# A change to a kernel

A Trainium2 kernel in raw Bass. Each change is traced through the code before it is run; then its result is given, and at the end why.

## The inputs

From the reference program:

~~~python
D_MODEL = 1024
BATCH = 1
SEQ = 512
DEPTH = 2
GRID_W = 64
CTX_LEN = 256
N_MIXERS = 3
BLOCK = 128
ROPE_BASE = 10000.0
RMS_EPS = 1e-6
N_MOD = 6
A_HEADS = 8
A_KV_HEADS = 2
A_GROUP = A_HEADS // A_KV_HEADS
A_HEAD_DIM = D_MODEL // A_HEADS
A_WINDOW = 128
A_SCALE = A_HEAD_DIM ** -0.5
A_QKV = (A_HEADS + 2 * A_KV_HEADS) * A_HEAD_DIM
B_WIDTH = D_MODEL
B_BLOCKS = 4
B_BLOCK_W = B_WIDTH // B_BLOCKS
B_CONV_W = 4
B_CONV_PAD_L = (B_CONV_W - 1) // 2
B_LRU_C = 8.0
C_HEADS = 8
C_NOPE = 128
C_ROPE = 64
C_VDIM = 128
C_Q_RANK = D_MODEL // 2
C_KV_RANK = D_MODEL // 4
C_SCALE = (C_NOPE + C_ROPE) ** -0.5
C_IN = C_Q_RANK + C_KV_RANK + C_ROPE
FFN_HIDDEN = ((8 * D_MODEL + 3 * 256 - 1) // (3 * 256)) * 256
kernel_name = 'hybrid_dit_swa_rglru_mla_interleaved'
~~~

The reference program's inputs, by name, type and shape:

~~~text
x: float32 [1, 512, 1024]
c: float32 [1, 1024]
ctx: float32 [1, 256, 1024]
c_ctx: float32 [1024]
ada_w: float32 [2, 1024, 6144]
ada_b: float32 [2, 6144]
norm_g: float32 [2, 4, 1024]
ffn_w_gu: float32 [2, 1024, 5632]
ffn_w_down: float32 [2, 2816, 1024]
a_w_qkv: float32 [1, 1024, 1536]
a_sinks: float32 [1, 8]
a_w_o: float32 [1, 1024, 1024]
b_w_in: float32 [1, 1024, 2048]
b_conv_w: float32 [1, 4, 1024]
b_conv_b: float32 [1, 1024]
b_lam: float32 [1, 2, 1024]
b_w_a: float32 [1, 2, 4, 256, 256]
b_b_a: float32 [1, 2, 1024]
b_w_x: float32 [1, 2, 4, 256, 256]
b_b_x: float32 [1, 2, 1024]
b_w_out: float32 [1, 1024, 1024]
c_w_in: float32 [0, 1024, 832]
c_g_q: float32 [0, 512]
c_g_kv: float32 [0, 256]
c_w_uq: float32 [0, 512, 1536]
c_w_ukv: float32 [0, 256, 2048]
c_w_out: float32 [0, 1024, 1024]
~~~

## The kernel

This version passes the check below. Parts that the changes do not touch are left out, as marked.

~~~python
from contextlib import ExitStack
import numpy as np
import concourse.bass as bass
from concourse import mybir
F = mybir.dt.float32
R = mybir.dt.float32r
ALU = mybir.AluOpType
ACT = mybir.ActivationFunctionType
AX = mybir.AxisListType.X
P = 128
D = 1024
KT = D // P
SEQ, CTX = 512, 256
TOK = CTX + SEQ
TT = TOK // P
CT = CTX // P
HID = 2816
HT = HID // P
HEADS, KVH, GROUP = 8, 2, 4
SCALE = float(P) ** -0.5
EPS = 1e-6
CH = 1024
RING = 3
HALF = 512
NEG = -1.0e30
GRID_W, ROPE_BASE = 64, 10000.0
NBLK = 4
C_G, C_CW, C_CB, C_LAM, C_BA, C_BX, NCOL = 0, 32, 64, 72, 88, 104, 120
# ... lines 29 to 35 stand in the diff
        order.append((("qkv", j), 1))
        order += [(("ada", a), 4) for a in QKV_ADA.get(j, ())]
    order += [(("ada", a), 4) for a in UNIT_ADA.values()]
    for j in range(8):
        order.append((("o", j), 1))
# ... lines 41 to 48 stand in the diff
    at, n = {}, 0
    for key, count in order:
        at[key] = n
        n += count
    return order, at, n
ORDER, AT, CHUNKS = plan()
def landed_table():
    count, got = [0] * RING, []
    for key, number in ORDER:
# ... lines 58 to 63 left out
NORMS = [(0, 0, range(0, TT)), (0, 1, range(0, TT)), (1, 0, range(0, TT)), (1, 1, range(CT, TT))]
UPDATES = [(0, 0, range(0, TT)), (0, 1, range(0, TT)), (1, 0, range(CT, TT)), (1, 1, range(CT, TT))]
NORM_ROW0 = [0, 6, 12, 18]
# ... lines 67 to 77 left out
for _, _, _, w0, nw in UNITS:
    kts = list(range(CT)) + list(range(w0, w0 + nw))
    GRPS.append([kts[k:k + 2] for k in range(0, len(kts), 2)])
# ... lines 81 to 87 stand in the diff
    with ExitStack() as st:
# ... lines 89 to 92 left out
        hi = sb("hT_hi", [P, KT, TOK], R)
        lo = sb("hT_lo", [P, KT, TOK], R)
        raw = sb("w_raw", [P, RING, CH])
        whi = sb("w_hi", [P, RING, CH], R)
        wlo = sb("w_lo", [P, RING, CH], R)
        ident = sb("ident", [P, P])
# ... lines 99 to 102 left out
        stage = sb("stage_rows", [NCOL, P])
        stage_c = sb("stage_c", [16, P])
        cols = sb("cols", [P, NCOL])
        mod = sb("mod_cols", [P, 2, 4, KT, 2])
        modrow = sb("mod_rows", [5, 2, HALF])
        stat = sb("stat", [P, 3, TT])
# ... lines 109 to 119 left out
        K = 1024
# ... lines 121 to 127 left out
        hrow = ar("h_rows", 24 * K, [P, TT, D])
# ... lines 129 to 132 left out
        V = ar("V", 30 * K, [P, TT, 2 * P])
# ... lines 134 to 138 left out
        S = ar("scores", 36 * K, [P, SR, 2, 5 * P])
        PT = ar("probsT", 56 * K, [P, PR, HALF])
# ... lines 141 to 154 left out
        ps = st.enter_context(nc.psum_tensor("ps", [P, 8, HALF], F))
        raw_landed = [sem(f"raw_landed{i}") for i in range(RING)]
        x_landed = [sem(f"x_landed{i}") for i in range(TT)]
# ... lines 158 to 161 left out
        w_hi, w_lo, w_used = sem("w_hi_ready"), sem("w_lo_ready"), sem("w_used")
        zeroed, start_tr, silu_done, s4_done, cols_done = (
            sem("zeroed"), sem("start_tr"), sem("silu_done"), sem("s4_done"), sem("cols_done"))
        sp_act, sp_dve = sem("sp_act"), sem("sp_dve")
        row_moved, ada_out, ada_done, ada_step = sem("row_moved"), sem("ada_out"), sem("ada_done"), sem("ada_step")
        n_ssq, n_mean, n_rstd, n_row = sem("n_ssq"), sem("n_mean"), sem("n_rstd"), sem("n_row")
        n_tr, n_hi, n_tmp, n_lo = sem("n_tr"), sem("n_hi"), sem("n_tmp"), sem("n_lo")
        u_ssq, u_mean, u_rstd, u_scaled, x_even, x_odd = (
            sem("u_ssq"), sem("u_mean"), sem("u_rstd"), sem("u_scaled"), sem("x_even_added"), sem("x_odd_added"))
        qkv_moved, rope_mul, rope_done, qk_tr, qk_moved = (
            sem("qkv_moved"), sem("rope_mul"), sem("rope_done"), sem("qk_tr"), sem("qk_moved"))
# ... lines 173 to 176 left out
        y_moved = sem("y_moved")
        silu_r, prod_r, ahi_r, alo_r, down_mm, down_add = [], [], [], [], [], []
# ... lines 179 to 185 left out
        in_act, conv, u_hi, u_lo = sem("in_act"), sem("conv"), sem("u_hi"), sem("u_lo")
        bd_mm, sig, decay_exp, tanh_r, a_sq, iu_r, v_r, sqrt_r, b_r, scan_r, h_r, z_r, z_hi, z_lo = (
            sem("bd_mm"), sem("sigmoid"), sem("decay_exp"), sem("tanh_r"), sem("a_sq"), sem("iu_r"),
            sem("v_r"), sem("sqrt_r"), sem("b_r"), sem("scan_r"), sem("h_r"), sem("z_r"),
            sem("z_hi"), sem("z_lo"))
# ... lines 191 to 202 left out
        def _(eng):
# ... lines 204 to 210 left out
            def load_cols512(n, w, j, cc):
                load(n, w[2 * j * P:(2 * j + 2) * P, cc * HALF:(cc + 1) * HALF].rearrange("(k p) n -> p k n", p=P), two_by)
# ... lines 213 to 245 left out
            for key, count in ORDER:
# ... lines 247 to 263 left out
                        eng.dma_start(snk[:, :], sinks[0:1, :].to_broadcast((P, HEADS))).then_inc(att_landed, 16)
# ... lines 265 to 271 stand in the diff
                    load(n, b_w_in[0].rearrange("(k p) n -> p k n", p=P)[:, :, m * P:(m + 1) * P], eight_by)
                elif key[0] == "bd":
                    _, b, d = key
                    eng.wait_ge(w_lo, n - RING + 1)
# ... lines 276 to 285 left out
        def _(eng):
# ... lines 287 to 293 left out
            def splits_to(end):
                while done[0] < min(end, CHUNKS):
                    split(done[0])
                    done[0] += 1
            def ada_row(a):
                n = AT["ada", a] + 3
                splits_to(n + 3)
                eng.wait_ge(w_used, n + 1)
                if a >= 2:
                    eng.wait_ge(ada_out, a - 1)
                eng.activation(modrow[0:4, a % 2, :], ps[0:4, ada_banks(a)[0], :], ACT.Copy).then_inc(row_moved, 1)
# ... lines 305 to 309 left out
            def norm_square(k, i):
                t = NORMS[k][2][i]
                if k == 0:
                    eng.wait_ge(x_landed[t], 16)
# ... lines 314 to 319 stand in the diff
                square(y[:, t, :], ustat[:, 0, t:t + 1], u_ssq, UPD0[k] + i)
            def norm_affine(k):
                li, which, _ = NORMS[k]
                eng.wait_ge(ada_done, 12 * li + (4 if which == 0 else 10))
                seq = NORM_TR0[k]
                for t0, t1 in NORM_GRP[k]:
                    v = 1 if t0 == 0 else 0
                    for ct in range(KT):
# ... lines 328 to 330 left out
                        eng.activation(ntmp[:, seq % 4, 0:(t1 - t0) * P], ps[:, seq % 8, 0:(t1 - t0) * P], ACT.Identity,
                                       bias=mod[:, li, 2 * which, ct, v:v + 1],
                                       scale=mod[:, li, 2 * which + 1, ct, v:v + 1]).then_inc(n_tmp, 1)
                        seq += 1
            def update_norm(ku, kn, ready):
                n = len(UPDATES[ku][2])
                for i in range(n + 4):
                    if i < n:
# ... lines 339 to 344 stand in the diff
                w = TOK if li == 0 else SEQ
                def gated(n0, q, t, v):
                    eng.wait_ge(w_used, n0 + 2 + 2 * t + v * 12)
# ... lines 348 to 371 left out
                with eng.Fori(0, 5) as v:
                    for s in range(2):
# ... lines 374 to 395 stand in the diff
                splits_to(n + 3)
                eng.wait_ge(w_used, n + 1)
# ... lines 398 to 461 left out
            for j in range(8):
                n = AT["o", j]
                splits_to(n + 3)
                if j % 4 == 3:
                    eng.wait_ge(w_used, n + 1)
                    half = j // 4
                    for i in range(TT):
                        eng.activation(y[:, i, half * HALF:(half + 1) * HALF], ps[:, i, :], ACT.Copy).then_inc(y_moved, 1)
                for a in O_ADA.get(j, ()):
                    ada_row(a)
            update_norm(0, 1, lambda i: eng.wait_ge(y_moved, 6 + i + 1))
# ... lines 473 to 504 stand in the diff
                    if n:
# ... lines 506 to 508 left out
                    for m in range(2):
                        for g, (dst, col) in enumerate(((rr, C_BA), (ii, C_BX))):
# ... lines 511 to 513 left out
                            else:
                                eng.wait_ge(w_used, c + 1)
# ... lines 516 to 522 stand in the diff
                        k = 8 * d + 2 * n + m
                        eng.wait_ge(sig, 4 * e + 2 * m + 1)
# ... lines 525 to 549 stand in the diff
            def split(n, v=0):
                eng.wait_ge(w_hi, n + 1 + v * 12)
                s = n % RING
                eng.tensor_tensor(wlo[:, s, :], raw[:, s, :], whi[:, s, :].bitcast(F), ALU.subtract).then_inc(w_lo, 1)
            def splits_to(end):
                while done[0] < min(end, CHUNKS):
                    split(done[0])
                    done[0] += 1
            def ada_finish(a):
                li, c = a // 12, a % 12
                m, half = c // 2, c % 2
                splits_to(AT["ada", a] + 6)
                eng.wait_ge(ada_out, a + 1)
                if m in (2, 5):
                    gm = m // 3
                    eng.wait_ge(gate_landed[li + li * gm], 64 if li == 0 else 16)
                    for v in range(2 if li == 0 else 1):
                        g = gate[:, v, gm, half * HALF:(half + 1) * HALF]
                        ins = eng.tensor_tensor(g, ps[:, ada_banks(a)[1 - v], :], g, ALU.mult)
                    ins.then_inc(ada_done, 1)
                    return
                idx = m if m < 2 else m - 1
                for v in range(2):
                    src = ps[:, ada_banks(a)[1], 0:8].rearrange("p (t v) -> p v t", v=2)[:, v, :]
                    dst = mod[:, li, idx, 4 * half:4 * half + 4, v]
                    if idx % 2 == 0:
                        ins = eng.tensor_copy(dst, src)
                    else:
                        g0 = C_G + 8 * (2 * li + idx // 2) + 4 * half
                        ins = eng.scalar_tensor_tensor(dst, src, 1.0, cols[:, g0:g0 + 4], ALU.add, ALU.mult)
                ins.then_inc(ada_done, 1)
# ... lines 581 to 602 stand in the diff
                    if kn is not None and 0 <= i - 2 < n:
                        mean(tiles[i - 2], stat, n_ssq, NORM_ROW0[kn] + i - 2, n_mean)
                    if 0 <= i - 1 < n and (i - 1) % 2 == 0:
# ... lines 606 to 613 stand in the diff
                def lo_part(s, t0, t1, ct):
                    eng.wait_ge(n_hi, s + 1)
                    eng.tensor_tensor(lo[:, ct, t0 * P:t1 * P], ntmp[:, s % 4, 0:(t1 - t0) * P],
                                      hi[:, ct, t0 * P:t1 * P].bitcast(F), ALU.subtract).then_inc(n_lo, 1)
# ... lines 618 to 623 left out
            def ffn(li):
# ... lines 625 to 629 left out
                def product(q, t, par):
# ... lines 631 to 635 left out
                    eng.tensor_tensor(s, s, up, ALU.mult).then_inc(prod_r[li], 1)
# ... lines 637 to 644 stand in the diff
                            eng.wait_ge(w_used, last_chunk + 1 + v * 12)
                        to = y[:, tiles[o // 2], (o % 2) * HALF:(o % 2 + 1) * HALF]
                        eng.tensor_tensor(to, ps[:, o % 4, :], to, ALU.add).then_inc(down_add[li], 1)
                def step(n0, i, par, v):
# ... lines 649 to 654 left out
                    down_adds(i - 1, n0 + 5, v)
# ... lines 656 to 668 stand in the diff
            eng.tensor_copy(s4[:, :, 0:4:2], sv).then_inc(s4_done, 1)
            eng.wait_ge(s4_done, 1)
# ... lines 671 to 687 stand in the diff
                w = nh * P
# ... lines 689 to 770 left out
            for un, (t, g, h0, w0, nw) in enumerate(UNITS):
                if un + 1 < NU:
                    normalise(un + 1)
                if un + 2 < NU:
                    maxima(un + 2)
                eng.wait_ge(o_hi, un + 1)
# ... lines 777 to 783 stand in the diff
                    ada_finish(a)
# ... lines 785 to 822 stand in the diff
                        eng.wait_ge(a_sq, s + 1)
# ... lines 824 to 829 stand in the diff
                        s = 2 * e + m
# ... lines 831 to 843 left out
                        else:
                            eng.tensor_tensor_scan(h[:, m, 0:CTX][:, ::-1], a[:, m, 0:CTX][:, ::-1],
                                                   b[:, m, 0:CTX][:, ::-1], 0.0, ALU.mult, ALU.add).then_inc(scan_r, 1)
                            eng.wait_ge(scan_r, 2 * s + 1)
# ... lines 848 to 864 stand in the diff
                eng.wait_ge(means, number + 1)
                eng.tensor_tensor(src[:, 2, t:t + 1], src[:, 1, t:t + 1], mhalf[:, :], ALU.pow).then_inc(signal, 1)
            def update_norm(ku, kn):
                li, m, tiles = UPDATES[ku]
                n = len(tiles)
                for i in range(n + 4):
                    if i < n:
                        rstd(ustat, tiles[i], u_mean, UPD0[ku] + i, u_rstd)
                    if 0 <= i - 1 < n and (i - 1) % 2:
                        t = tiles[i - 1]
                        eng.wait_ge(u_scaled, UPD0[ku] + i)
                        eng.tensor_tensor(x[:, t, :], x[:, t, :], y[:, t, :], ALU.add).then_inc(x_odd, 1)
                    if kn is not None and 0 <= i - 2 < n:
                        rstd(stat, tiles[i - 2], n_mean, NORM_ROW0[kn] + i - 2, n_rstd)
# ... lines 879 to 888 left out
                    eng.tensor_tensor(qrot[:, i, 0:w], qrot[:, i, 0:w], rtmp[:, r % 2, 0:w], ALU.add).then_inc(rope_done, 1)
# ... lines 890 to 896 stand in the diff
                    for m in range(2):
# ... lines 898 to 902 left out
                        eng.wait_ge(sig, 4 * e + 2 * m + 2)
                        eng.tensor_tensor(ii[d][:, m, :], ii[d][:, m, :], u[:, m, :], ALU.mult).then_inc(iu_r, 1)
                for m in range(2):
# ... lines 906 to 917 stand in the diff
            def mm3(to, a_hi, a_lo, b_hi, b_lo, start, stop):
                eng.matmul(to, a_hi, b_hi, start=start, stop=False)
                eng.matmul(to, a_hi, b_lo, start=False, stop=False)
# ... lines 921 to 932 stand in the diff
                    for kk in range(2):
                        k = 2 * j + kk
                        for part in (whi, wlo):
# ... lines 936 to 941 stand in the diff
                    for v in range(2 if li == 0 else 1):
                        ins = eng.matmul(ps[:, res if v == 0 else acc, :], selb[:, v, :], modrow[:, a % 2, :], start=True, stop=True)
                else:
                    for t in range(4):
                        ins = eng.matmul(ps[:, res, 2 * t:2 * t + 2], modrow[:, a % 2, t * P:(t + 1) * P], selc[:, :],
                                         start=True, stop=True)
                ins.then_inc(ada_out, 1)
            def norm_transposes(k):
                rows, seq = NORM_ROW0[k], NORM_TR0[k]
                for t0, t1 in NORM_GRP[k]:
                    rows += t1 - t0
                    eng.wait_ge(n_row, rows)
                    for ct in range(KT):
                        if seq >= NORM_TR0[k] + 8:
                            eng.wait_ge(n_tmp, seq - 7)
                        for t in range(t0, t1):
                            ins = eng.transpose(ps[:, seq % 8, (t - t0) * P:(t - t0 + 1) * P],
# ... lines 959 to 962 left out
            def token_major(name, tiles, acc, bank):
                for j in acc:
                    n = AT[name, j]
                    ready(n)
                    for kk in range(2):
                        k = 2 * (j % 4) + kk
                        for i, t in enumerate(tiles):
                            bank_no = bank(j, i)
                            h_hi, h_lo = hi[:, k, t * P:(t + 1) * P], lo[:, k, t * P:(t + 1) * P]
                            w = slice(kk * HALF, (kk + 1) * HALF)
                            if k == 0:
                                yield j, i
                            ins = mm3(ps[:, bank_no, :], h_hi, h_lo, whi[:, n % RING, w], wlo[:, n % RING, w],
                                      k == 0, k == KT - 1)
                    ins.then_inc(w_used, 1)
            def channel_major(n, parts, col0=0, v=0, kts=range(KT), src=None, norm_seq=None):
                src_hi, src_lo = src if src else (hi, lo)
                for i, k in enumerate(kts):
                    if norm_seq is not None:
                        eng.wait_ge(n_lo, norm_seq + k + 1)
                    w_h = whi[:, n % RING, col0 + i * P:col0 + (i + 1) * P]
                    w_l = wlo[:, n % RING, col0 + i * P:col0 + (i + 1) * P]
                    for to, tok in parts:
                        ins = mm3(to, w_h, w_l, src_hi[:, k, tok], src_lo[:, k, tok], i == 0, i == len(kts) - 1)
                return ins
            def ffn(li, norm_seq):
                b = AT["ffn", li]
                tiles = UPDATES[2 * li + 1][2]
                nd = 2 * len(tiles)
                cuts = [(0, 384), (384, 768)] if li == 0 else [(CTX, TOK)]
                def up(n0, i, t, v, first):
                    for s in range(2):
                        n = n0 + 2 * t + s
# ... lines 996 to 1005 stand in the diff
                        channel_major(n, parts, norm_seq=norm_seq if first and t == 0 and s == 0 else None).then_inc(w_used, 1)
                def down(n, j, par, v):
                    ready(n + 1, v)
                    eng.wait_ge(alo_r[li], 2 * j + 2)
                    if not isinstance(j, int) or j < HT // 2 - 1:
# ... lines 1011 to 1017 stand in the diff
                            s = (n + t) % RING
                            ins = mm3(ps[:, o % 4, :], ahi[:, par, t, tk], alo[:, par, t, tk], whi[:, s, w], wlo[:, s, w],
# ... lines 1020 to 1026 left out
                with eng.Fori(0, 5) as v:
                    for s in range(2):
                        n0, i = b + 4 + 6 * s, 1 + s + 2 * v
# ... lines 1030 to 1046 stand in the diff
            def qk_transposes(cc):
                nh = 4 if cc < 2 else 2
                eng.wait_ge(ada_done, {0: 7, 1: 9, 2: 9}[cc])
                for t in range(TT):
# ... lines 1051 to 1059 left out
                    for h in range(nh):
                        ins = eng.transpose(ps[:, 6 + s % 2, h * P:(h + 1) * P], src[:, h * P:(h + 1) * P], ident[:, :])
                    ins.then_inc(qk_tr, 1)
            for j in range(12):
# ... lines 1064 to 1071 stand in the diff
            eng.wait_ge(qkv_moved, 24)
            eng.wait_ge(qk_moved, 18)
# ... lines 1074 to 1110 left out
            for un in range(NU):
                eng.wait_ge(s_prob, 2 * (un + 1))
                for i in range(len(GRPS[un])):
                    turn(un, i)
                    if i == 0 and un + 2 < NU:
                        scores(un + 2)
# ... lines 1117 to 1147 stand in the diff
                    ready(c)
                    for m in range(2):
                        for g in range(2):
# ... lines 1151 to 1153 left out
                            for k in range(2):
                                at_w = (2 * g + k) * 2 * P + m * P
                                w_h, w_l = whi[:, c % RING, at_w:at_w + P], wlo[:, c % RING, at_w:at_w + P]
                                for to, tok in ((ps[:, 4 * g, 0:384], slice(0, 384)),
# ... lines 1158 to 1168 stand in the diff
def shape_constants():
# ... lines 1170 to 1182 left out
def kernel(**inputs):
# ... lines 1184 to 1190 left out
    for name, a in arrays.items():
        args.append(nc.dram_tensor(name, a.shape, mybir.dt.from_np(a.dtype), kind="ExternalInput").ap())
    args.append(nc.dram_tensor("out_latents", (1, SEQ, D), F, kind="ExternalOutput").ap())
# ... lines 1194 to 1196 left out
~~~

## The check

Each version is built for the chip and then run in the instruction-level simulator with its race detector on. The run must end, and the outputs must be finite and agree with the reference within bounds. A version can fail by a data race, a semaphore race, a deadlock, NaN or inf, wrong values, a read of memory that it has not written, or a refusal by the build. The simulator fills memory that was never written with NaN and refuses most reads of bytes that still belong to an earlier tile.

## Change 1, to the kernel above

~~~diff
--- before.py
+++ after.py
@@ -29,7 +29,8 @@
 QKV_ADA = {0: (4,), 2: (5,), 4: (6,), 6: (7,), 8: (8,)}
 UNIT_ADA = {0: 9, 2: 10, 4: 11}
 O_ADA = {1: (12,), 3: (13,), 5: (14,), 6: (15,)}
-GATES_FIRST = (2, 3, 0, 1)
+IN_ADA = {1: 16, 3: 17}
+OUT_ORDER = [(0, 0), (0, 1), (0, 2), (1, 0), (1, 1), (1, 2), (0, 3), (1, 3)]
 def plan():
     order = [(("ada", c), 4) for c in range(4)]
     for j in range(12):
@@ -41,8 +42,10 @@
         order += [(("ada", a), 4) for a in O_ADA.get(j, ())]
     order.append((("ffn", 0), 3 * HT))
     for n in range(NBLK):
-        order += [(("in", n, j), 1) for j in GATES_FIRST]
-        order += [(("ada", 16 + 2 * n + d), 4) for d in range(2)]
+        for j in range(4):
+            order.append((("in", n, j), 1))
+            if j in IN_ADA:
+                order.append((("ada", IN_ADA[j] + 2 * n), 4))
         order += [(("bd", n, d), 1) for d in range(2)]
     order += [(("out", j), 1) for j in range(8)]
     order.append((("ffn", 1), 3 * HT))
@@ -81,7 +84,10 @@
 GR0 = [sum(len(k) for k in GRPS[:u]) for u in range(NU + 1)]
 SR, PR = 4, 5
 def ada_banks(a):
+    if a < 4:
+        return 6 - a % 2, 7
     return (1, 2) if a in UNIT_ADA.values() else (6, 7)
+ZEROED = 4
 def trunk(nc, x_in, c_in, ctx_in, cctx_in, ada_w, ada_b, norm_g, w_gu, w_down, w_qkv, sinks, w_o,
           b_w_in, conv_w, conv_b, lam, w_a, b_a, w_x, b_x, b_w_out,
           rope_c, rope_s, win_mask, eye, sel, sel_c, out):
@@ -265,7 +271,7 @@
                 elif key[0] == "o":
                     load_cols512(n, w_o[0], key[1] % 4, key[1] // 4)
                 elif key[0] == "out":
-                    load_cols512(n, b_w_out[0], key[1] % 4, key[1] // 4)
+                    load_cols512(n, b_w_out[0], OUT_ORDER[key[1]][1], OUT_ORDER[key[1]][0])
                 elif key[0] == "in":
                     _, b, j = key
                     m = 2 * b + j if j < 2 else KT + 2 * b + j - 2
@@ -314,6 +320,12 @@
                 else:
                     wait_x(eng, k - 1, i)
                 square(x[:, t, :], stat[:, 0, t:t + 1], n_ssq, NORM_ROW0[k] + i)
+            def norm_row(k, i):
+                t = NORMS[k][2][i]
+                eng.wait_ge(n_rstd, NORM_ROW0[k] + i + 1)
+                if k == 2 and i == 0:
+                    eng.wait_ge(w_used, AT["ffn", 0] + 3 * HT)
+                eng.activation(hrow[:, t, :], x[:, t, :], ACT.Copy, scale=stat[:, 2, t:t + 1]).then_inc(n_row, 1)
             def update_square(k, i, ready):
                 t = UPDATES[k][2][i]
                 ready(i)
@@ -339,6 +351,8 @@
                         update_square(ku, i, ready)
                     if kn is not None and 0 <= i - 2 < n:
                         norm_square(kn, i - 2)
+                    if kn is not None and 0 <= i - 3 < n:
+                        norm_row(kn, i - 3)
             def ffn(li):
                 b = AT["ffn", li]
                 hw = 384 if li == 0 else HALF
@@ -374,22 +388,24 @@
                         step(b + 4 + 6 * s, 1 + s + 2 * v, (1 + s) % 2, v)
                 done[0] = b + 65
                 splits_to(b + 66)
-            for t in range(TT):
-                src = ctx_in[0, t * P:(t + 1) * P, :] if t < CT else x_in[0, (t - CT) * P:(t - CT + 1) * P, :]
-                eng.dma_start(x[:, t, :], src).then_inc(x_landed[t], 16)
             pieces = [(C_G + 8 * (2 * li + wh), norm_g[li, 2 * wh:2 * wh + 1, :], 8) for li in range(2) for wh in range(2)]
             pieces += [(C_CW, conv_w[0], 32), (C_CB, conv_b, 8), (C_LAM, lam[0], 16), (C_BA, b_a[0], 16), (C_BX, b_x[0], 16)]
             for row, src, n in pieces:
                 eng.dma_start(stage[row:row + n, :], src.rearrange("a (t p) -> (a t) p", p=P)).then_inc(cols_landed, 16)
+            for t in range(TT):
+                src = ctx_in[0, t * P:(t + 1) * P, :] if t < CT else x_in[0, (t - CT) * P:(t - CT + 1) * P, :]
+                eng.dma_start(x[:, t, :], src).then_inc(x_landed[t], 16)
             eng.wait_ge(start_tr, 1)
             eng.activation(silu_c[:, :, :], ps[:, 7, 0:16].rearrange("p (v k) -> p v k", v=2), ACT.Silu).then_inc(silu_done, 1)
             splits_to(3)
-            for a in range(2):
+            for a in range(4):
                 ada_row(a)
-            for i in range(TT):
-                norm_square(0, i)
-            for a in range(2, 4):
-                ada_row(a)
+                if a < 3:
+                    norm_square(0, 2 * a)
+                    norm_square(0, 2 * a + 1)
+                if a:
+                    norm_row(0, 2 * a - 2)
+                    norm_row(0, 2 * a - 1)
             norm_affine(0)
             def qkv_move(cc):
                 n = AT["qkv", 4 * cc + 3]
@@ -473,32 +489,38 @@
             splits_to(AT["ffn", 0] + 3)
             norm_affine(1)
             ffn(0)
-            update_norm(1, 2, lambda i: eng.wait_ge(down_add[0], 12 * (HT // 2 - 1) + 2 * i + 3))
-            splits_to(AT["in", 0, GATES_FIRST[0]] + 3)
+            update_norm(1, 2, lambda i: eng.wait_ge(down_add[0], 12 * (HT // 2 - 1) + 2 * i + 2 + ZEROED))
+            splits_to(AT["in", 0, 0] + 3)
             norm_affine(2)
+            def z_hi_parts(tiles):
+                for ct in tiles:
+                    eng.wait_ge(z_r, ct + 1)
+                    eng.activation(hi[:, ct, CTX:TOK], z[:, ct, :], ACT.Copy).then_inc(z_hi, 1)
             for n in range(NBLK):
+                nxt = AT["in", n + 1, 0] if n + 1 < NBLK else AT["out", 0]
                 for j in range(2):
-                    c = AT["in", n, 2 + j]
-                    splits_to(c + 3)
-                    eng.wait_ge(w_used, c + 1)
-                    eng.activation(z[:, 2 * n + j, :], ps[:, 4 + j, :], ACT.Gelu_apprx_tanh).then_inc(in_act, 1)
-                for j in range(2):
-                    c, q = AT["in", n, j], 2 * n + j
+                    c, q, k = AT["in", n, j], 2 * n + j, 2 - 2 * j
                     splits_to(c + 3)
                     eng.wait_ge(w_used, c + 1)
                     if n:
                         eng.wait_ge(iu_r, 4 * n)
                         eng.wait_ge(u_lo, 2 * n)
                     w1, cb = cols[:, C_CW + 8 + q:C_CW + 9 + q], cols[:, C_CB + q:C_CB + q + 1]
-                    eng.activation(u[:, j, 0:CTX], ps[:, 2 * j, 0:CTX], ACT.Identity, bias=cb, scale=w1).then_inc(in_act, 1)
-                    eng.activation(u[:, j, CTX:TOK], ps[:, 2 * j + 1, :], ACT.Identity, bias=cb, scale=w1).then_inc(in_act, 1)
+                    eng.activation(u[:, j, 0:CTX], ps[:, k, 0:CTX], ACT.Identity, bias=cb, scale=w1).then_inc(in_act, 1)
+                    eng.activation(u[:, j, CTX:TOK], ps[:, k + 1, :], ACT.Identity, bias=cb, scale=w1).then_inc(in_act, 1)
+                ada_row(16 + 2 * n)
                 for j in range(2):
                     eng.wait_ge(conv, 6 * (2 * n + j + 1))
                     if n:
                         eng.wait_ge(w_used, AT["bd", n - 1, 1] + 1)
                     eng.activation(uhi[:, j, :], u[:, j, :], ACT.Copy).then_inc(u_hi, 1)
-                for d in range(2):
-                    ada_row(16 + 2 * n + d)
+                    c = AT["in", n, 2 + j]
+                    splits_to(c + 3)
+                    eng.wait_ge(w_used, c + 1)
+                    eng.activation(z[:, 2 * n + j, :], ps[:, 4 + j, :], ACT.Gelu_apprx_tanh).then_inc(in_act, 1)
+                if n == NBLK - 1:
+                    z_hi_parts(range(KT - 2))
+                ada_row(17 + 2 * n)
                 for d in range(2):
                     c, e = AT["bd", n, d], 2 * n + d
                     splits_to(c + 3)
@@ -516,7 +538,6 @@
                             bias = cols[:, col + 8 * d + 2 * n + m:col + 8 * d + 2 * n + m + 1]
                             eng.activation(dst[d][:, m, :].rearrange("p (h w) -> p h w", h=2),
                                            ps[:, 4 * g:4 * g + 2, 0:384], ACT.Sigmoid, bias=bias).then_inc(sig, 1)
-                splits_to(AT["bd", n, 1] + 4)
                 for e in (2 * n, 2 * n + 1):
                     for m in range(2):
                         d = e % 2
@@ -525,25 +546,27 @@
                         eng.activation(aa[d][:, m, :], rr[d][:, m, :], ACT.Exp, scale=dec[:, 0, k:k + 1]).then_inc(decay_exp, 1)
                         eng.wait_ge(decay_exp, 2 * e + m + 1)
                         eng.activation(rr[d][:, m, :], rr[d][:, m, :], ACT.Tanh, scale=dec[:, 1, k:k + 1]).then_inc(tanh_r, 1)
+                    splits_to(nxt + 2 + e % 2)
                 for e in (2 * n, 2 * n + 1):
                     for m in range(2):
                         eng.wait_ge(v_r, 2 * e + m + 1)
                         eng.activation(rr[e % 2][:, m, :], rr[e % 2][:, m, :], ACT.Sqrt).then_inc(sqrt_r, 1)
-            splits_to(AT["out", 0] + 3)
-            for ct in range(KT):
-                eng.wait_ge(z_r, ct + 1)
-                eng.activation(hi[:, ct, CTX:TOK], z[:, ct, :], ACT.Copy).then_inc(z_hi, 1)
-            for half in range(2):
-                n = AT["out", 4 * half + 3]
+                    splits_to(nxt + 4)
+            for j in range(8):
+                n = AT["out", j]
                 splits_to(n + 3)
-                eng.wait_ge(w_used, n + 1)
-                for i in range(4):
-                    eng.activation(y[:, CT + i, half * HALF:(half + 1) * HALF], ps[:, 4 * half + i, :], ACT.Copy).then_inc(y_moved, 1)
+                if j == 3:
+                    z_hi_parts(range(KT - 2, KT))
+                if OUT_ORDER[j][1] == 3:
+                    half = OUT_ORDER[j][0]
+                    eng.wait_ge(w_used, n + 1)
+                    for i in range(4):
+                        eng.activation(y[:, CT + i, half * HALF:(half + 1) * HALF], ps[:, 4 * half + i, :], ACT.Copy).then_inc(y_moved, 1)
             update_norm(2, 3, lambda i: eng.wait_ge(y_moved, 12 + 4 + i + 1))
             splits_to(AT["ffn", 1] + 3)
             norm_affine(3)
             ffn(1)
-            update_norm(3, None, lambda i: eng.wait_ge(down_add[1], 8 * (HT // 2 - 1) + 2 * i + 3))
+            update_norm(3, None, lambda i: eng.wait_ge(down_add[1], 8 * (HT // 2 - 1) + 2 * i + 2 + ZEROED))
         @block.vector
         def _(eng):
             done = [0]
@@ -581,22 +604,19 @@
             def mean(t, src, ssq, number, signal):
                 eng.wait_ge(ssq, number + 1)
                 eng.tensor_scalar(src[:, 1, t:t + 1], src[:, 0, t:t + 1], 1.0 / D, EPS, ALU.mult, ALU.add).then_inc(signal, 1)
-            def norm_row(k, i):
-                t = NORMS[k][2][i]
-                eng.wait_ge(n_rstd, NORM_ROW0[k] + i + 1)
-                eng.tensor_scalar(hrow[:, t, :], x[:, t, :], stat[:, 2, t:t + 1], None, ALU.mult).then_inc(n_row, 1)
             def update_scale(k, i):
                 li, m, tiles = UPDATES[k]
                 t = tiles[i]
                 eng.wait_ge(u_rstd, UPD0[k] + i + 1)
                 eng.scalar_tensor_tensor(y[:, t, :], y[:, t, :], ustat[:, 2, t:t + 1],
                                          gate[:, 1 if t < CT else 0, m, :], ALU.mult, ALU.mult).then_inc(u_scaled, 1)
-            def update_norm(ku, kn):
+            def update_norm(ku, kn, adds=lambda i: None):
                 li, m, tiles = UPDATES[ku]
                 n = len(tiles)
                 eng.wait_ge(ada_done, 12 * li + (6 if m == 0 else 12))
                 for i in range(n + 4):
                     if i < n:
+                        adds(i)
                         mean(tiles[i], ustat, u_ssq, UPD0[ku] + i, u_mean)
                     if 0 <= i - 1 < n:
                         update_scale(ku, i - 1)
@@ -606,8 +626,6 @@
                         t = tiles[i - 1]
                         eng.wait_ge(u_scaled, UPD0[ku] + i)
                         eng.tensor_tensor(x[:, t, :], x[:, t, :], y[:, t, :], ALU.add).then_inc(x_even, 1)
-                    if kn is not None and 0 <= i - 3 < n:
-                        norm_row(kn, i - 3)
             def norm_split(k):
                 seq = NORM_TR0[k]
                 todo = [(t0, t1, ct) for t0, t1 in NORM_GRP[k] for ct in range(KT)]
@@ -637,8 +655,8 @@
                     eng.wait_ge(ahi_r[li], q + 1)
                     eng.tensor_tensor(alo[:, par, t, 0:w], sg[:, t, 0:w], ahi[:, par, t, 0:w].bitcast(F),
                                       ALU.subtract).then_inc(alo_r[li], 1)
-                def down_adds(j, last_chunk, v):
-                    for o in range(nd):
+                def down_adds(j, last_chunk, v, outputs=range(nd)):
+                    for o in outputs:
                         if o < nd - 1:
                             eng.wait_ge(down_mm[li], (nd - 1) * j + o + 1)
                         else:
@@ -656,13 +674,13 @@
                 splits_to(b + 5)
                 product(0, 0, 0)
                 product(1, 1, 0)
-                eng.wait_ge(down_add[li], 1)
+                eng.wait_ge(down_add[li], ZEROED)
                 with eng.Fori(0, 5) as v:
                     for s in range(2):
                         step(b + 4 + 6 * s, 1 + s + 2 * v, (1 + s) % 2, v)
                 done[0] = b + 65
                 splits_to(b + 66)
-                down_adds(HT // 2 - 1, b + 65, 0)
+                return lambda i: down_adds(HT // 2 - 1, b + 65, 0, (2 * i, 2 * i + 1))
             eng.wait_ge(silu_done, 1)
             eng.wait_ge(zeroed, 1)
             sv = silu_c[:, :, :].rearrange("p v k -> p k v")
@@ -671,17 +689,16 @@
             eng.tensor_tensor(s4[:, :, 1:4:2], sv, s4[:, :, 0:4:2].bitcast(F), ALU.subtract).then_inc(s4_done, 1)
             splits_to(3)
             eng.wait_ge(start_tr, 2)
-            eng.tensor_copy(cols[:, :], ps[:, 6, 0:NCOL]).then_inc(cols_done, 1)
+            eng.tensor_copy(cols[:, :], ps[:, 4, 0:NCOL]).then_inc(cols_done, 1)
             eng.wait_ge(cols_done, 1)
-            for a in range(2):
-                ada_finish(a)
-            for i in range(TT):
-                mean(i, stat, n_ssq, i, n_mean)
-                if i:
-                    norm_row(0, i - 1)
-            norm_row(0, TT - 1)
-            for a in range(2, 4):
-                ada_finish(a)
+            for a in range(4):
+                splits_to(AT["ada", a] + 6)
+                if a < 3:
+                    mean(2 * a, stat, n_ssq, 2 * a, n_mean)
+                    mean(2 * a + 1, stat, n_ssq, 2 * a + 1, n_mean)
+                if a:
+                    ada_finish(a - 1)
+            ada_finish(3)
             norm_split(0)
             def rope(cc):
                 nh = 4 if cc < 2 else 2
@@ -777,7 +794,9 @@
                 eng.tensor_tensor(lo[:, h0:h0 + 2, t * P:(t + 1) * P], ps[:, 7, 0:2 * P].rearrange("p (h q) -> p h q", h=2),
                                   hi[:, h0:h0 + 2, t * P:(t + 1) * P].bitcast(F), ALU.subtract).then_inc(o_lo, 1)
                 if un in UNIT_ADA:
-                    ada_finish(UNIT_ADA[un])
+                    splits_to(AT["ada", UNIT_ADA[un]] + 6)
+                if un - 1 in UNIT_ADA:
+                    ada_finish(UNIT_ADA[un - 1])
             for j in range(8):
                 splits_to(AT["o", j] + 3)
                 for a in O_ADA.get(j, ()):
@@ -785,38 +804,46 @@
             update_norm(0, 1)
             splits_to(AT["ffn", 0] + 3)
             norm_split(1)
-            ffn(0)
-            update_norm(1, 2)
-            splits_to(AT["in", 0, GATES_FIRST[0]] + 3)
+            update_norm(1, 2, ffn(0))
+            splits_to(AT["in", 0, 0] + 3)
             norm_split(2)
+            def z_lo_parts(tiles):
+                for ct in tiles:
+                    eng.wait_ge(z_hi, ct + 1)
+                    eng.tensor_tensor(lo[:, ct, CTX:TOK], z[:, ct, :], hi[:, ct, CTX:TOK].bitcast(F),
+                                      ALU.subtract).then_inc(z_lo, 1)
             def taps(n, j):
                 q = 2 * n + j
                 k0 = 12 * n + 6 * j
                 step = 0
                 for k, dt in ((0, -1), (2, 1), (3, 2)):
                     wk = cols[:, C_CW + 8 * k + q:C_CW + 8 * k + q + 1]
-                    for s, (t0, t1, src) in enumerate(((0, CTX, ps[:, 2 * j, 0:CTX]), (CTX, TOK, ps[:, 2 * j + 1, :]))):
+                    for s, (t0, t1, src) in enumerate(((0, CTX, ps[:, 2 - 2 * j, 0:CTX]), (CTX, TOK, ps[:, 3 - 2 * j, :]))):
                         w = t1 - t0
                         a, e = max(0, -dt), w - max(0, dt)
                         if step < 2:
-                            eng.wait_ge(in_act, 6 * n + 2 + 2 * j + s + 1)
+                            eng.wait_ge(in_act, 6 * n + 2 * j + s + 1)
                         else:
                             eng.wait_ge(conv, k0 + step - 1)
                         eng.scalar_tensor_tensor(u[:, j, t0 + a:t0 + e], src[:, a + dt:e + dt], wk,
                                                  u[:, j, t0 + a:t0 + e], ALU.mult, ALU.add).then_inc(conv, 1)
                         step += 1
             for n in range(NBLK):
-                for j in range(2):
-                    splits_to(AT["in", n, 2 + j] + 3)
+                nxt = AT["in", n + 1, 0] if n + 1 < NBLK else AT["out", 0]
                 for j in range(2):
                     splits_to(AT["in", n, j] + 3)
                     taps(n, j)
+                splits_to(AT["ada", 16 + 2 * n] + 6)
                 for j in range(2):
                     eng.wait_ge(u_hi, 2 * n + j + 1)
                     eng.tensor_tensor(ulo[:, j, :], u[:, j, :], uhi[:, j, :].bitcast(F), ALU.subtract).then_inc(u_lo, 1)
-                for d in range(2):
-                    ada_finish(16 + 2 * n + d)
-                splits_to(AT["bd", n, 1] + 4)
+                    splits_to(AT["in", n, 2 + j] + 3)
+                    if j == 0:
+                        ada_finish(16 + 2 * n)
+                if n == NBLK - 1:
+                    z_lo_parts(range(KT - 2))
+                splits_to(AT["bd", n, 0] + 3)
+                ada_finish(17 + 2 * n)
                 for e in (2 * n, 2 * n + 1):
                     for m in range(2):
                         s = 2 * e + m
@@ -824,6 +851,7 @@
                         eng.wait_ge(tanh_r, s + 1)
                         eng.scalar_tensor_tensor(rr[e % 2][:, m, :], a2[m][:, :], 1.0, rr[e % 2][:, m, :],
                                                  ALU.add, ALU.mult).then_inc(v_r, 1)
+                    splits_to(nxt + 2 + e % 2)
                 for e in (2 * n, 2 * n + 1):
                     d = e % 2
                     for m in range(2):
@@ -848,17 +876,15 @@
                             eng.tensor_tensor_scan(h[:, m, CTX:TOK][:, ::-1], a[:, m, CTX:TOK][:, ::-1],
                                                    b[:, m, CTX:TOK][:, ::-1], h[:, m, 0:1],
                                                    ALU.mult, ALU.add).then_inc(scan_r, 1)
-            splits_to(AT["out", 0] + 3)
-            for ct in range(KT):
-                eng.wait_ge(z_hi, ct + 1)
-                eng.tensor_tensor(lo[:, ct, CTX:TOK], z[:, ct, :], hi[:, ct, CTX:TOK].bitcast(F), ALU.subtract).then_inc(z_lo, 1)
-            for half in range(2):
-                splits_to(AT["out", 4 * half + 3] + 3)
+                    splits_to(nxt + 4)
+            for j in range(8):
+                splits_to(AT["out", j] + 3)
+                if j == 3:
+                    z_lo_parts(range(KT - 2, KT))
             update_norm(2, 3)
             splits_to(AT["ffn", 1] + 3)
             norm_split(3)
-            ffn(1)
-            update_norm(3, None)
+            update_norm(3, None, ffn(1))
         @block.gpsimd
         def _(eng):
             def rstd(src, t, means, number, signal):
@@ -890,7 +916,7 @@
             update_norm(0, 1)
             wait_x(eng, 0, 4)
             wait_x(eng, 0, 5)
-            eng.memset(y[:, :, :], 0.0).then_inc(down_add[0], 1)
+            eng.memset(y[:, :, :], 0.0).then_inc(down_add[0], ZEROED)
             update_norm(1, 2)
             for n in range(NBLK):
                 for e in (2 * n, 2 * n + 1):
@@ -906,12 +932,12 @@
                     eng.wait_ge(scan_r, 8 * n + 4 + 2 * m + 2)
                     eng.tensor_tensor(hsum[:, m, :], hsum[:, m, :], ii[1][:, m, CTX:TOK], ALU.add).then_inc(h_r, 1)
                     eng.wait_ge(h_r, 2 * n + m + 1)
-                    eng.wait_ge(in_act, 6 * n + 1 + m)
+                    eng.wait_ge(in_act, 6 * n + 5 + m)
                     eng.tensor_tensor(z[:, 2 * n + m, :], hsum[:, m, :], z[:, 2 * n + m, :], ALU.mult).then_inc(z_r, 1)
             update_norm(2, 3)
             wait_x(eng, 2, 2)
             wait_x(eng, 2, 3)
-            eng.memset(y[:, CT:TT, :], 0.0).then_inc(down_add[1], 1)
+            eng.memset(y[:, CT:TT, :], 0.0).then_inc(down_add[1], ZEROED)
             update_norm(3, None)
         @block.tensor
         def _(eng):
@@ -921,12 +947,12 @@
                 return eng.matmul(to, a_lo, b_hi, start=False, stop=stop)
             def ready(n, v=0):
                 eng.wait_ge(w_lo, n + 1 + v * 12)
-            def ada(a, banks_free=lambda: None):
-                li, c = a // 12, a % 12
+            def ada_sums(a):
                 acc, res = ada_banks(a)
-                banks_free()
-                if a:
+                if a >= 4:
                     eng.wait_ge(ada_done, a)
+                elif a >= 2:
+                    eng.wait_ge(row_moved, a - 1)
                 for j in range(4):
                     n = AT["ada", a] + j
                     ready(n)
@@ -936,6 +962,11 @@
                             ins = eng.matmul(ps[:, acc, :], s4[:, k, :], part[:, n % RING, kk * HALF:(kk + 1) * HALF],
                                              start=(k == 0 and part is whi), stop=(k == KT - 1 and part is wlo))
                     ins.then_inc(w_used, 1)
+            def ada_result(a):
+                li, c = a // 12, a % 12
+                acc, res = ada_banks(a)
+                if a:
+                    eng.wait_ge(ada_done, a)
                 eng.wait_ge(row_moved, a + 1)
                 eng.wait_ge(bias_landed[a % 2], 16 * (a // 2 + 1))
                 if c // 2 in (2, 5):
@@ -996,10 +1027,12 @@
                         ready(n, v)
                         if s == 0 and not first:
                             if t == 0:
-                                eng.wait_ge(down_add[li], nd * (i - 1) + 1)
+                                eng.wait_ge(down_add[li], nd * (i - 1) + ZEROED - (4 - len(cuts)))
                                 eng.wait_ge(prod_r[li], 2 * i - 1)
                             else:
                                 eng.wait_ge(prod_r[li], 2 * i)
+                        if s == 1 and t == 0 and not first:
+                            eng.wait_ge(down_add[li], nd * (i - 1) + ZEROED)
                         parts = [(ps[:, 4 * t + 2 * s + k, 0:c1 - c0], slice(c0, c1)) for k, (c0, c1) in enumerate(cuts)]
                         if first and t == 0 and s == 0:
                             eng.wait_ge(n_tmp, norm_seq + 2)
@@ -1011,7 +1044,7 @@
                         eng.wait_ge(prod_r[li], 2 * j + 3)
                     for o in range(nd):
                         if o >= 4:
-                            eng.wait_ge(down_add[li], nd * j + o - 2)
+                            eng.wait_ge(down_add[li], nd * j + o - 3 + ZEROED)
                         tk = slice((o // 2) * P, (o // 2 + 1) * P)
                         w = slice((o % 2) * HALF, (o % 2 + 1) * HALF)
                         for t in range(2):
@@ -1030,17 +1063,20 @@
                         for t in range(2):
                             up(n0, i, t, v, False)
                         down(n0 + 4, s + 2 * v, s, v)
-                eng.wait_ge(down_add[li], nd * (HT // 2 - 1) + 1)
+                eng.wait_ge(down_add[li], nd * (HT // 2 - 1) + ZEROED)
                 down(b + 64, HT // 2 - 1, 0, 0)
             eng.wait_ge(c_landed, 48)
             eng.transpose(ps[:, 7, 0:16], stage_c[:, :], ident[0:16, 0:16]).then_inc(start_tr, 1)
             eng.wait_ge(cols_landed, 16 * 9)
-            eng.transpose(ps[:, 6, 0:NCOL], stage[:, :], ident[0:NCOL, 0:NCOL]).then_inc(start_tr, 1)
+            eng.transpose(ps[:, 4, 0:NCOL], stage[:, :], ident[0:NCOL, 0:NCOL]).then_inc(start_tr, 1)
             eng.wait_ge(s4_done, 2)
             eng.wait_ge(sel_landed, 32)
             eng.wait_ge(cols_done, 1)
             for a in range(4):
-                ada(a)
+                ada_sums(a)
+                if a:
+                    ada_result(a - 1)
+            ada_result(3)
             eng.wait_ge(ada_done, 4)
             seq = norm_transposes(0)
             eng.wait_ge(n_lo, seq + KT)
@@ -1064,8 +1100,12 @@
                 for jj, i in token_major("qkv", range(TT), [j], lambda j, i: i):
                     if jj >= 4:
                         eng.wait_ge(qkv_moved, 6 * (jj // 4 - 1) + i + 1)
+                for a in QKV_ADA.get(j - 1, ()):
+                    ada_result(a)
                 for a in QKV_ADA.get(j, ()):
-                    ada(a, (lambda: eng.wait_ge(qk_moved, 6)) if j >= 6 else (lambda: None))
+                    if j >= 6:
+                        eng.wait_ge(qk_moved, 6)
+                    ada_sums(a)
                 if j in (5, 9):
                     qk_transposes((j - 5) // 4)
             qk_transposes(2)
@@ -1117,31 +1157,41 @@
                     if i:
                         values(un, i - 1)
                 values(un, len(GRPS[un]) - 1)
+                if un - 1 in UNIT_ADA:
+                    ada_result(UNIT_ADA[un - 1])
                 if un in UNIT_ADA:
-                    ada(UNIT_ADA[un])
+                    ada_sums(UNIT_ADA[un])
             eng.wait_ge(o_hi, len(UNITS))
             eng.wait_ge(o_lo, len(UNITS))
             for j in range(8):
                 for jj, i in token_major("o", range(TT), [j], lambda j, i: i):
                     if jj >= 4:
                         eng.wait_ge(y_moved, i + 1)
+                for a in O_ADA.get(j - 1, ()):
+                    ada_result(a)
                 for a in O_ADA.get(j, ()):
-                    ada(a)
+                    ada_sums(a)
             eng.wait_ge(ada_done, 16)
             ffn(0, norm_transposes(1))
             norm_seq = norm_transposes(2)
-            eng.wait_ge(n_tmp, norm_seq + 6)
+            eng.wait_ge(n_tmp, norm_seq + 4)
             for n in range(NBLK):
-                if n:
-                    eng.wait_ge(sig, 8 * n)
-                for j in GATES_FIRST:
+                for j in range(4):
                     c = AT["in", n, j]
                     ready(c)
-                    parts = [(ps[:, 2 * j, 0:CTX], slice(0, CTX))] if j < 2 else []
-                    parts += [(ps[:, 2 * j + 1 if j < 2 else 2 + j, :], slice(CTX, TOK))]
-                    channel_major(c, parts, norm_seq=norm_seq if n == 0 and j == GATES_FIRST[0] else None).then_inc(w_used, 1)
-                for d in range(2):
-                    ada(16 + 2 * n + d)
+                    if j == 1 and n:
+                        eng.wait_ge(sig, 8 * n)
+                    if j == 2 and n == 0:
+                        eng.wait_ge(n_tmp, norm_seq + 6)
+                    if j < 2:
+                        parts = [(ps[:, 2 - 2 * j, 0:CTX], slice(0, CTX)), (ps[:, 3 - 2 * j, :], slice(CTX, TOK))]
+                    else:
+                        parts = [(ps[:, 2 + j, :], slice(CTX, TOK))]
+                    channel_major(c, parts, norm_seq=norm_seq if n == 0 and j == 0 else None).then_inc(w_used, 1)
+                    if j == 2:
+                        ada_result(16 + 2 * n)
+                    if j in IN_ADA:
+                        ada_sums(IN_ADA[j] + 2 * n)
                 eng.wait_ge(u_lo, 2 * n + 2)
                 for d in range(2):
                     c, e = AT["bd", n, d], 2 * n + d
@@ -1158,11 +1208,23 @@
                                                 (ps[:, 4 * g + 1, 0:384], slice(384, 768))):
                                     ins = mm3(to, w_h, w_l, uhi[:, k, tok], ulo[:, k, tok], k == 0, k == 1)
                             ins.then_inc(bd_mm if 2 * m + g < 3 else w_used, 1)
-            eng.wait_ge(z_lo, KT)
+                    if d == 0:
+                        ada_result(17 + 2 * n)
+            eng.wait_ge(z_lo, KT - 2)
             eng.wait_ge(sig, 4 * 2 * NBLK)
             eng.wait_ge(ada_done, 24)
-            for jj, i in token_major("out", range(CT, TT), range(8), lambda j, i: 4 * (j // 4) + i):
-                pass
+            for jj, (half, pair) in enumerate(OUT_ORDER):
+                if pair == 3:
+                    eng.wait_ge(z_lo, KT)
+                n = AT["out", jj]
+                ready(n)
+                for kk in range(2):
+                    k, w = 2 * pair + kk, slice(kk * HALF, (kk + 1) * HALF)
+                    for i in range(4):
+                        tok = slice((CT + i) * P, (CT + i + 1) * P)
+                        ins = mm3(ps[:, 4 * half + i, :], hi[:, k, tok], lo[:, k, tok], whi[:, n % RING, w], wlo[:, n % RING, w],
+                                  k == 0, k == KT - 1)
+                ins.then_inc(w_used, 1)
             ffn(1, norm_transposes(3))
 _TRUNK_INS = ["x", "c", "ctx", "c_ctx", "ada_w", "ada_b", "norm_g", "ffn_w_gu", "ffn_w_down", "a_w_qkv", "a_sinks",
               "a_w_o", "b_w_in", "b_conv_w", "b_conv_b", "b_lam", "b_w_a", "b_b_a", "b_w_x", "b_b_x", "b_w_out"]
~~~

### Trace

1. The hunks in order.
- Plan: `in` order becomes 0, 1, ada 16+2n, 2, 3, ada 17+2n, then bd; `OUT_ORDER` permutes the out chunks.
- `ada_banks`: a<4 accumulates in bank 6 (even) or 5 (odd), result in bank 7. `ZEROED = 4`.
- SP: out loads follow `OUT_ORDER`.
- Scalar: gains `norm_row`; start loop, block-1 loop and out loop reordered; z_hi in two parts.
- Vector: loses `norm_row`; final down_adds spread over `update_norm`; `cols` read from bank 4; `ada_finish` delayed by one.
- Gpsimd: memsets add 4 to `down_add`; `in_act` index 6n+5+m.
- Tensor: `ada` split into `ada_sums`/`ada_result`; `in` gate banks 4, 5, conv banks 2,3 then 0,1; out loop rewritten.

2. Start, banks. The cols transpose goes to bank 4 and vector copies it before `cols_done`; tensor waits `cols_done` 1. Bank 7 holds the silu source; `s4_done` 2 follows `silu_done`, which follows that read. `ada_sums(0)` uses 6, (1) uses 5, `ada_sums(2)` uses 6 after `row_moved` 1, `ada_sums(3)` uses 5 after `row_moved` 2. `ada_result(a)` waits `ada_done` a, so bank 7 is free. For a=2 and 3, m=c//2=1, not a gate, so acc is not written by the result.

3. Start, liveness. Does scalar `ada_row(2)` wait on something behind it? It splits to AT+6, then `w_used`, then `ada_out` 1. `ada_out` 1 comes from `ada_result(0)`, issued after `ada_sums(1)`, needing `row_moved` 1 and bias. Scalar between rows: `ada_row(1)`, squares 2,3, `norm_row(0,0)`, which waits `n_rstd` 1. That needs gpsimd rstd after `means`, from vector mean 0, issued at a=0 after `splits_to(AT+6)`=6. Vector splits 3..5 need `w_hi` 6, done by scalar's `ada_row(0)` (n=3, splits_to 6). Good. Vector a=1: splits to 10, needing scalar split 9 in `ada_row(1)` (n=7, splits_to 10), before `norm_row(0,0)`. Then mean 2 and 3 need `n_ssq` 4, from the squares before `norm_row(0,0)`. `ada_finish(0)` then needs `ada_out` 1. No cycle. Ring slot: tensor's `w_used` for chunk 3 precedes split 6; the sum of `ada_sums(1)` needs splits 4..7 only.

4. `modrow` reuse: row 2 overwrites slot 0 after `ada_out` 1, the existing `ada_out, a-1` wait. Row 3 waits `ada_out` 2, produced by `ada_result(1)` after `ada_sums(2)`, which needs `ada_done` 1 from vector's a=1 `ada_finish(0)`. Vector's a=2 mean 4 needs `n_ssq` 5 from scalar after `ada_row(2)`; that precedes `ada_finish(1)`, but `ada_result(1)` does not need it. Then norm_rows 2 and 3 use rstds of means 2 and 3, already issued. The loop drains. Later `norm_transposes(0)` waits `n_row` and `ada_done` 4, so banks 4 to 7 are free.

5. `hrow` on scalar: who else reads those bytes? Arena aliasing is omitted, but `if k == 2` waits for all ffn 0 `w_used`. For k=1 and k=3 the old writer stood on vector, behind vector's own earlier arena accesses; on scalar it needs waits that cover them. For k=1, `norm_row(1,0)` waits `n_rstd`, which follows vector's mean in `update_norm(0,1)`, after its o-phase work, so every vector attention access comes before that mean's increment; tensor's o matmuls waited `o_lo`, and `y_moved` follows all o work. For k=2, sg/ahi are read and alo is written by vector before `alo_r`, which tensor consumes before its last `w_used`. For k=3, `n_rstd` follows scan, `h_r` and `z_r`, then z_lo, then out matmuls and `y_moved`. hsum and z end with z_lo 8, awaited at pair 3. Ends closed by data flow.

6. Does scalar `norm_row(k,i-3)` stall `update_norm`? At i, vector's mean i-3 and gpsimd rstd precede; scalar square i-2 was issued before. x reads: `wait_x` in norm_square(i-3) orders the update. The following x writes come an update later, after `n_row`-fed transposes.

7. `ffn` counts. Memset gives 4, so adds for index i, output o finish at nd·i+4+o+1. Before, base was 1. `up` with i: banks 4t+2s+k. t=0, s=0 uses banks 0,1 (li 0, cuts 2) or 0 (li 1). Wait nd(i-1)+4-(4-2)=nd(i-1)+2. down(i-1) is issued after up(i), so the last down before up(i) is j=i-2, whose adds end at nd(i-1)+4. Adds of that j at outputs nd-4..nd-1 touch banks 0..3; +2 means outputs through nd-3 done, banks 0 and 1 free. For li=1, 4-1=3: wait +1, output nd-4 (bank 0) done. s=1 uses banks 2,3 (li 0) or 2 (li 1) and waits +4. In i=1, nd·0+2 is met only by the memset's jump to 4; no partial value exists. For the Fori register i the arithmetic is linear. `down` o≥4: needs output o-4 of j: nd·j+4+o-3 = `nd*j+o-3+ZEROED`. Correct.

8. Down before its own outputs 0..3: down(j) runs after up(j+1), which used banks 0-3; `prod_r 2j+3` was the existing wait, unchanged. Final down waits nd·10+4, the end of j=9. Good.

9. Last adds: lambda runs outputs 2i,2i+1 before mean i. Scalar waits nd·10+2i+2+4: outputs to 2i+1 complete value nd·10+4+2i+2. Exact. Vector mean(i) needs `u_ssq` i+1, which needs those adds first. Deadlock on PSUM? Tensor needs outputs 0,1 added for o=4; adds(2) waits o=4,5. Between, vector does mean 0 and 1, `update_scale(0)`, whose inputs come from scalar and gpsimd; scalar is at square i, not dependent on tensor except `norm_square`/`norm_row`, which depend on x updates only. `wait_ge(ada_done...)` is already met. For o=nd-1 the `w_used` wait b+66 comes from the same down. Progress holds.

10. Vector update then splits: are splits up to b+66 done before the adds? `splits_to(b+66)` stays in ffn. Good.

11. Block 1 tensor. n=0: `in 0` writes banks 2,3 after `n_tmp` norm_seq+4; norm transposes use seq%8. The page gives no printed count of `NORM_TR0`, but the ground is symmetric: the prior code waited +6 for banks 4,5 first (seq multiple of 8). Banks 2,3 are seq+2 and seq+3, freed by +4; `norm_seq` inside channel_major covers later reads. Banks 0,1 were freed earlier. Gate banks 4,5 wait +6. ada bank 6 needs n_tmp 7 and 8: channel_major j=0 awaited `n_lo` norm_seq+8, after n_tmp. Closed.

12. Middle n=1: `in 0` writes banks 2,3 before `sig` 8n. Which bd sums occupy banks? bd uses `ps[:,4*g,..]` and 4g+1: banks 0,1,4,5. Banks 2,3 hold only conv, read by taps. Taps of n-1 on banks 2,3 finished before `u_lo` 2n, which tensor awaited before bd n-1. `in 1` (banks 0,1) waits `sig` 8n, and j=2,3 (4,5) follow. z's Gelu reads of 4,5 must precede bd: bd's tensor waits `u_lo 2n+2`, which permits only... u_lo j=1 needs u_hi 2n+2; scalar issues uhi(1) before Gelu for j=1. Does bd d=0 wait on Gelu j=1 of bank 5? Between stand scalar `ada_row(17+2n)` and lines 1151 to 1153, partly hidden; `ready(bd 0)` needs w_lo of bd chunk c, needing scalar split c. Scalar order: Gelu 1, `ada_row(17)`, which splits to AT+6, i.e. bd 0 is AT+4 and bd 1 AT+5. Could scalar split bd 0 before Gelu 1? Gelu step's `splits_to(AT["in",n,3]+3)`: in 3 then ada at +1..+4, bd at +5; so splits reach +2. bd 0's split is in `ada_row(17)`, after Gelu 1 in issue order, and ScalarE is strict FIFO; Gelu j=1 raises in_act on completion, yet split completion follows in that queue. In addition w_lo needs `w_hi` at n+1 in count.

13. Is that order enough for the race detector? Bd 0 writes bank 4/5 after w_lo(bd 0), which follows scalar split bd 0, issued many instructions after Gelu; `ada_row(17)` itself waits `w_used` n+1 for chunk in its sum. The semaphores on one engine's compute instructions increment in order, as w_hi does among splits. An engine in FIFO order completing in order gives the edge.

14. `in_act` counts: conv acts 4 per n first, then Gelu 2. Taps wait 6n+2j+s+1: conv piece (j,s) is 6n+2j+s+1. z multiply waits 6n+5+m. Exact.

15. Scalar/vector liveness in n. Vector: taps, splits ada 16 +6, `u_hi` 1, ulo, splits in 2 +3, `ada_finish(16)`. Tensor `ada_result(16+2n)` follows in 2; it needs row_moved from scalar `ada_row(16+2n)`, which needs `w_used` of ada chunk 3 only and splits to in 3+1... n+3 = chunks through in 3. Split in 3's slot is the ada chunk 1 slot, used already. Split of in 3 is before in 2 use, slots distinct: fine. Scalar Gelu 0 splits to in2+3 (ada 17 first). Vector j=1 waits u_hi 2n+2: scalar issues it after Gelu 0, needing in 2 with w_lo of in 2, which vector splits in `splits_to(ada16+6)`. Good. Tensor `ada_sums(17)` waits `ada_done` 17+2n from `ada_finish(16)`, issued after ulo j=0. Fine.

16. n=3: z_hi parts 0..5 wait `z_r` 6, from gpsimd n≤2; their hi writes overwrite hT_hi while tensor reads hi for `in` 3? `z_hi_parts` follows Gelu 1, after w_used of in 3. All reads of hi are done. z_lo likewise: z_hi waits. ulo/other users hold their own buffers.

17. Vector between bd: `ada_finish(17+2n)` waits `ada_out` from `ada_result(17+2n)`, issued after bd d=0, so vector must have bd 0 split first: `splits_to(AT["bd",n,0]+3)` covers bd 0, bd 1 and the next chunk. Does the next chunk's split need `w_hi` from scalar too early? Scalar in bd d=0 does splits_to(c+3), before its sigmoids' waits; slot of nxt is (c+2)%3, = ada chunk 3's slot, used. Good. `nxt+2` needs the slots of bd 0 and bd 1; scalar does it after e=2n, all sigmoids having been fed. nxt+3 needs bd 1 used; nxt+4 needs slot of nxt used: chunk nxt+3 shares nxt's slot, and `splits_to(nxt+4)` covers up to nxt+3, requiring `in n+1,0` done on tensor.

18. Is that a cycle? Tensor runs `in 0` of n+1 after bd n without `sig`, into banks 2,3: free. So it completes. For n=3, nxt is `out 0`: tensor waits `z_lo` KT-2, given before, `sig` 32 and `ada_done` 24, given; out 0 is half 0, pair 0, ready. But at e%2=0, `splits_to(nxt+2)`, then +3, then +4: the last appears in the sqrt loop of e=2n on scalar, waiting no later item. Gpsimd has no direct wait on nxt, and tensor's matmuls of nxt wait for none of its later results. Fine.

19. Out: order (0,0..2),(1,0..2),(0,3),(1,3). Banks 0-3 and 4-7 are disjoint per half; start at k=0, stop at k=7. Tensor needs `z_lo` 8 at jj=6. Scalar z_hi 6,7 at j=3 after splits_to out 3+3, i.e. chunk 5, whose slot is out 2's: not blocked. Bank 7 held ada result 23, read before `ada_done` 24; bank 0,1,4,5 by `sig`; bank 6 by row_moved. Moves wait out 6 and 7 `w_used`. Loads use the same `OUT_ORDER`.

20. Deferred ada in attention: UNIT_ADA banks 1,2, `ada_sums(un)` then result at un+1; the bank sharing with scores or values rests on omitted lines. Before, `ada` at un wrote both banks within one slot; now bank 2 is written after unit un+1's values. Result for 11 at un=5 needs NU>5; the plan implies more units. For QKV, results of j-1 come after token_major of j, whose banks are i = 0..5, not 6,7; but `qk_transposes` at j=5 and 9 use banks 6,7. QKV_ADA has 4 (after j=0) to 8 (after j=8): result of 8 lands at j=9 before `qk_transposes(1)`, which waits ada_done 9; at j=5, result 6 (j=4) lands likewise, before the wait of 7. The constants match. `ada_sums` at j=6 waits qk_moved 6. O_ADA result of 15 lands at j=7, before ada_done 16.

21. Weighing: every new count and bank handover on the printed lines closes. The riskiest access is bd 0 writing bank 5 behind the moved Gelu, closed by the split of bd 0 issued after it in `ada_row(17 + 2 * n)` and `ready(c)`. The hidden arena overlaps and the attention banks leave some doubt. The forecast is a pass.

Verdict before the run: it passes the check (chance of passing: 71 in 100).

### Result

The version failed with a data race.

~~~text
PsumBankConflict: PSUM bank conflict (core 0): PE WRITE(ps) and the earlier DVE READ(ps) both use PSUM bank 2, partitions 0-31, and nothing orders them: the earlier instruction is DVE instruction #736 and engine PE is only synchronized with DVE instructions through #732.
Prior Instruction I-3863 : DVE TensorTensor wait:S[down_mm0]>=121 out=[dt.float32@y_51_set+5120:[[6144, 128], [1, 512]]] in=[dt.float32@ps_set+1024:[[4096, 128], [1, 512]], dt.float32@y_51_set+5120:[[6144, 128], [1, 512]]] op=AluOpType.add  update:S[down_added0]++1
Current Instruction I-7850 :  PE Matmult out=[dt.float32@ps_set+1024:[[4096, 128], [1, 128]]] in=[dt.float32@ident_set:[[128, 128], [1, 128]], dt.float32@h_rows_52_set+256:[[6144, 128], [1, 128]]] start_tensor_calc=True stop_tensor_calc=True is_transpose=True tile_size=(128, 128) tile_position=(0, 0) 
~~~

## Trying a fix

DVE #736 waits `down_mm0` 121 = 11·10+o+1, so o=10: the last block's add from bank 2. PE's transpose reads h_rows tile 0, ct 2, into bank 2: `norm_transposes(2)`. The change moved the last adds into `update_norm(1, 2, ffn(0))`, two per pass. The moved scalar `norm_row` for tile 1 runs at i=4, after `update_square(4)` has awaited outputs 8 and 9; so `n_row` 14, likely the first group's count, orders PE only behind output 9. Outputs 10 and 11 still read banks 2 and 3. Formerly every add preceded vector's update. A repair can order these transposes behind all twelve final adds; one wait before them covers both banks. Update 2 follows no down adds and update 3 feeds no norm, so no other call shares the slip.

~~~diff
--- before.py
+++ after.py
@@ -1174,4 +1174,5 @@
             eng.wait_ge(ada_done, 16)
             ffn(0, norm_transposes(1))
+            eng.wait_ge(down_add[0], 12 * (HT // 2) + ZEROED)
             norm_seq = norm_transposes(2)
             eng.wait_ge(n_tmp, norm_seq + 4)
~~~

The memset's 4 and 11·12 adds bring `down_add[0]` to exactly 136, the new wait, so outputs 10 and 11 have left banks 2 and 3 before any transpose. Those adds need scalar and gpsimd work and the matmuls of `ffn(0)`, all ahead of the wait in PE order, so no cycle forms. The risk is a later fault in block 1 that this one hid; its printed counts and bank handovers close, so a pass is likely. Chance of passing: 82 in 100.

The patched version passed the check.

The pass in the simulator bears out the cause, and the count of 136 is reached: the wait holds every transpose of `norm_transposes(2)` behind the last adds of `ffn(0)`. The patched version was not run on a chip. It cures the fault. It gives up an overlap: the first transposes into banks 0 and 1 now wait for outputs 10 and 11 as well, and those into bank 2 for output 11. The first group's count stays a guess at left-out lines, one that the message's instruction numbers support.

## Why change 1 failed

The rule: accesses by PE and DVE to one bank and quadrant of PSUM must be ordered, whichever columns they touch; here a chain of waits has to bring PE's write after DVE's last read. Before the change, the adds' place ahead of vector's update and of its `norm_row` gave `n_row` that order. On a chip the transpose could overwrite sums not yet added, and the Trainium skill's PSUM page says that such a meeting in one bank and quadrant raises `PSUM_COLLISION`.

The trace in hindsight. Step 9 recounted the deferred adds for `u_ssq` and for deadlock, and closed on "Progress holds". It did not ask which engine next writes banks 0 to 3. Step 5 saw `norm_row` move to scalar but asked only about `hrow` bytes, not what order `n_row` had carried to PE. Step 11 handled the same transposes' banks only as freed by `n_tmp`, after they were written. Step 21's claim that every bank handover on the printed lines closes is therefore false.

The deferral alone loses the order: with `norm_row` still on vector, row 1 would be issued at i = 4, before `adds(5)`. The move to scalar alone would not lose it, since `norm_row` waits `n_rstd`, which follows a vector mean issued after all the adds. Setting scalar's wait at i = 4, which is 134, beside the 136 that all the adds reach would have shown the gap.

Step 15 has a slip: `in` 3 is seven chunks after `in` 0, so its ring slot is that of ada chunk 2 counted from 0, not chunk 1. Step 17 has another: `splits_to(nxt+2)` reaches chunk nxt+1 and needs the slot of bd 0; the slot of bd 1 is first needed by `splits_to(nxt+3)`. On scalar, chunk nxt+1 is split earlier still, by the `splits_to(c + 3)` of bd 1. Step 9 asks for outputs 0 and 1 before o = 4, where by step 7's count o = 4 needs output 0 alone. It also says that `norm_row` depends on x updates only, but `norm_row(2, 0)` waits for the last `w_used` of `ffn(0)`. The matmuls behind that count need the adds up to output 7, which vector makes at i = 3 without waiting for that row, so progress does hold. The race does not come from any of these slips.

To carry over. When PSUM evacuations are deferred into a later loop, or a signalling instruction moves to another engine, find the next TensorE write to each of those banks and count whether its waits still cover the last read.
